# Reworked kernel prologue: the first weight block carries three projection columns, its pieces follow the x tiles, and the first conv channel's gating is issued earlier

A Trainium2 kernel in Tile, reviewed for correctness before it was run.

## The reference

~~~python
import jax, jax.numpy as jnp
from jax import lax
import numpy as np
D_MODEL = 2048
BATCH = 1
SEQ = 512
DEPTH = 1
GRID_W = 64
MIX_DIM = D_MODEL
CONV_DIM = MIX_DIM // 2
NA_HEADS = 16
NA_HEAD_DIM = 64
NA_DIM = NA_HEADS * NA_HEAD_DIM
CONV_K = 31
WIN_H = 8
WIN_W = 16
IN_COLS = 2 * CONV_DIM + 3 * NA_DIM
D_FF = 5632
FFN_K = 3
EPS = 1e-6
kernel_name = "hybrid_conformer_conv_natten_convffn"
def rms_norm(x, g):
    xf = x.astype(jnp.float32)
    y = xf * lax.rsqrt(jnp.mean(xf * xf, axis=-1, keepdims=True) + EPS)
    return (y * g.astype(jnp.float32)).astype(x.dtype)
def layer_norm(x, g, b):
    xf = x.astype(jnp.float32)
    mu = jnp.mean(xf, axis=-1, keepdims=True)
    var = jnp.mean(jnp.square(xf - mu), axis=-1, keepdims=True)
    y = (xf - mu) * lax.rsqrt(var + EPS)
    return (y * g.astype(jnp.float32) + b.astype(jnp.float32)).astype(x.dtype)
def depthwise_conv(x, w, b):
    k = w.shape[0]
    c = x.shape[-1]
    y = lax.conv_general_dilated(
        x, w[:, None, :].astype(x.dtype), window_strides=(1,),
        padding=[(k // 2, k // 2)], dimension_numbers=("NWC", "WIO", "NWC"),
        feature_group_count=c)
    return y + b.astype(x.dtype)
def conformer_conv(u_val, u_gate, dw_w, dw_b, ln_g, ln_b):
    h = u_val * jax.nn.sigmoid(u_gate)
    h = depthwise_conv(h, dw_w, dw_b)
    h = layer_norm(h, ln_g, ln_b)
    return jax.nn.silu(h)
def neighborhood_attention(q, k, v, rpb):
    b, s, h, dh = q.shape
    rows = s // GRID_W
    kh = min(WIN_H, rows)
    kw = WIN_W
    qg = q.reshape(b, rows, GRID_W, h, dh) * (dh ** -0.5)
    kg = k.reshape(b, rows, GRID_W, h, dh)
    vg = v.reshape(b, rows, GRID_W, h, dh)
    cols = np.arange(GRID_W)
    col_start = np.clip(cols - kw // 2, 0, GRID_W - kw)
    col_idx = col_start[:, None] + np.arange(kw)[None, :]
    dc = col_idx - cols[:, None] + (WIN_W - 1)
    rpb_cols = rpb[:, :, dc].astype(jnp.float32)
    def row_block(r):
        rs = jnp.clip(r - kh // 2, 0, rows - kh)
        k_rows = lax.dynamic_slice_in_dim(kg, rs, kh, axis=1)
        v_rows = lax.dynamic_slice_in_dim(vg, rs, kh, axis=1)
        k_win = k_rows[:, :, col_idx]
        v_win = v_rows[:, :, col_idx]
        q_row = lax.dynamic_index_in_dim(qg, r, axis=1, keepdims=False)
        scores = jnp.einsum("bchd,bicjhd->bchij", q_row, k_win).astype(jnp.float32)
        dr = rs + jnp.arange(kh) - r + (WIN_H - 1)
        bias = rpb_cols[:, dr]
        scores = scores + jnp.transpose(bias, (2, 0, 1, 3))[None]
        p = jax.nn.softmax(scores.reshape(b, GRID_W, h, kh * kw), axis=-1)
        p = p.reshape(b, GRID_W, h, kh, kw).astype(v.dtype)
        return jnp.einsum("bchij,bicjhd->bchd", p, v_win)
    out = lax.map(row_block, jnp.arange(rows))
    return jnp.transpose(out, (1, 0, 2, 3, 4)).reshape(b, s, h * dh)
def setup_inputs(seed: int = 0) -> dict:
    key = jax.random.key(seed)
    ks = jax.random.split(key, 18)
    L = DEPTH
    def nrm(k, shape, scale):
        return jax.random.normal(k, shape, jnp.float32) * scale
    return {
        "x": nrm(ks[0], (BATCH, SEQ, D_MODEL), 1.0),
        "attn_norm_g": 1.0 + nrm(ks[1], (L, D_MODEL), 0.02),
        "w_in": nrm(ks[2], (L, D_MODEL, IN_COLS), D_MODEL ** -0.5),
        "conv_dw_w": nrm(ks[3], (L, CONV_K, CONV_DIM), CONV_K ** -0.5),
        "conv_dw_b": nrm(ks[4], (L, CONV_DIM), 0.02),
        "conv_ln_g": 1.0 + nrm(ks[5], (L, CONV_DIM), 0.02),
        "conv_ln_b": nrm(ks[6], (L, CONV_DIM), 0.02),
        "rpb": nrm(ks[7], (L, NA_HEADS, 2 * WIN_H - 1, 2 * WIN_W - 1), 0.1),
        "conv_out_g": 1.0 + nrm(ks[8], (L, CONV_DIM), 0.02),
        "na_out_g": 1.0 + nrm(ks[9], (L, NA_DIM), 0.02),
        "w_out": nrm(ks[10], (L, MIX_DIM, D_MODEL), MIX_DIM ** -0.5),
        "ffn_norm_g": 1.0 + nrm(ks[11], (L, D_MODEL), 0.02),
        "w_up": nrm(ks[12], (L, D_MODEL, 2 * D_FF), D_MODEL ** -0.5),
        "ffn_dw_w": nrm(ks[13], (L, FFN_K, 2 * D_FF), FFN_K ** -0.5),
        "ffn_dw_b": nrm(ks[14], (L, 2 * D_FF), 0.02),
        "w_down": nrm(ks[15], (L, D_FF, D_MODEL), D_FF ** -0.5),
        "final_norm_g": 1.0 + nrm(ks[16], (D_MODEL,), 0.02),
    }
def reference(x, attn_norm_g, w_in, conv_dw_w, conv_dw_b, conv_ln_g, conv_ln_b,
              rpb, conv_out_g, na_out_g, w_out, ffn_norm_g, w_up, ffn_dw_w,
              ffn_dw_b, w_down, final_norm_g):
    b, s, _ = x.shape
    split_pts = [CONV_DIM, 2 * CONV_DIM, 2 * CONV_DIM + NA_DIM, 2 * CONV_DIM + 2 * NA_DIM]
    for l in range(DEPTH):
        xn = rms_norm(x, attn_norm_g[l])
        proj = jnp.einsum("bsd,dc->bsc", xn, w_in[l])
        u_val, u_gate, q, k, v = jnp.split(proj, split_pts, axis=-1)
        y_conv = conformer_conv(u_val, u_gate, conv_dw_w[l], conv_dw_b[l],
                                conv_ln_g[l], conv_ln_b[l])
        heads = lambda t: t.reshape(b, s, NA_HEADS, NA_HEAD_DIM)
        y_na = neighborhood_attention(heads(q), heads(k), heads(v), rpb[l])
        mixed = jnp.concatenate([rms_norm(y_conv, conv_out_g[l]),
                                 rms_norm(y_na, na_out_g[l])], axis=-1)
        x = x + jnp.einsum("bsc,cd->bsd", mixed, w_out[l])
        xn = rms_norm(x, ffn_norm_g[l])
        up = jnp.einsum("bsd,df->bsf", xn, w_up[l])
        up = depthwise_conv(up, ffn_dw_w[l], ffn_dw_b[l])
        gate, val = jnp.split(up, 2, axis=-1)
        x = x + jnp.einsum("bsf,fd->bsd", jax.nn.silu(gate) * val, w_down[l])
    return rms_norm(x, final_norm_g)
_drawn_inputs = setup_inputs
def setup_inputs(seed=0):
    import zlib
    import numpy as np
    out = dict(_drawn_inputs(seed))
    spreads = {}
    factors = {'conv_dw_b': 2.711,
     'conv_ln_g': 4.234,
     'conv_ln_b': 4.912,
     'conv_out_g': 5.575,
     'na_out_g': 5.259,
     'ffn_norm_g': 5.03,
     'ffn_dw_b': 5.051,
     'final_norm_g': 2.902}
    for name, (base, spread) in spreads.items():
        noise = np.random.default_rng([zlib.crc32(name.encode()), seed]).standard_normal(out[name].shape)
        drawn = base * np.exp(spread * noise) if base else spread * noise
        out[name] = __import__('jax').numpy.asarray(drawn.astype(out[name].dtype))
    for name, factor in factors.items():
        out[name] = (out[name] * factor).astype(out[name].dtype)
    return out
~~~

## The kernel before

This version passed the check below.

~~~python
from contextlib import ExitStack, contextmanager
import numpy as np
import concourse.bass as bass
import concourse.tile as tile
from concourse import mybir
from concourse.masks import make_identity
from concourse._compat import with_exitstack
F32 = mybir.dt.float32
F32R = mybir.dt.float32r
AF = mybir.ActivationFunctionType
ALU = mybir.AluOpType
AX = mybir.AxisListType
P = 128
D = 2048
S = 512
GW = 64
CONV = 1024
HEADS = 16
DH = 64
NA = 1024
CK = 31
WH = 8
WW = 16
FF = 5632
EPS = 1e-6
KD = D // P
NC_ = CONV // P
NP_ = HEADS // 2
NF = FF // P
U = 8
PAD = CK // 2
KW = 32
BLK = 16
NB = GW // BLK
KC0 = [0, 8, 24, 32]
H = S // 2
NK = NF // 2
KEEP = 4
NT = 75
NR = 9
AHEAD = 3
FAR = 8
NW = 4
WARM = 11
SOONER = 100
TAPS = 4
NEG = -1.0e30
TURN = (3, 2, 4, 5, 1, 0, 6)
FIRST = (3, 5, 0)
TURN2 = (3, 0, 4, 1, 2, 6, 5)
Q = D // 2 // S
TAIL = 4
ROW = 2048
ORDER = "aaaqqaqaaaqqaqqq"
NORM_AT = 5
RA_AFTER = 5
PCOLS = [("g1", KD), ("dww", NC_ * CK), ("dwb", NC_), ("lng", NC_), ("lnb", NC_), ("cog", NC_),
         ("nag", NC_), ("g2", KD), ("fww", 2 * NF * 3), ("fwb", 2 * NF)]
POFF = {}
_o = 0
for _n, _w in PCOLS:
    POFF[_n] = _o
    _o += _w
NPAR = _o
@with_exitstack
def layer(ctx: ExitStack, tc: tile.TileContext, xT, xn, w_0, w_in, w_out, w_up, w_down, par, tab, g3, out):
    nc = tc.nc
    consts = ctx.enter_context(tc.tile_pool(name="consts", bufs=1))
    wpool = ctx.enter_context(tc.tile_pool(name="w", bufs=3))
    tp = ctx.enter_context(tc.tile_pool(name="t", bufs=NT))
    sm = ctx.enter_context(tc.tile_pool(name="sm", bufs=2))
    dram = ctx.enter_context(tc.tile_pool(name="dram", bufs=1, space=bass.MemoryType.DRAM))
    psm = ctx.enter_context(tc.tile_pool(name="psm", bufs=3, space=bass.MemoryType.PSUM))
    psa = ctx.enter_context(tc.tile_pool(name="psa", bufs=1, space=bass.MemoryType.PSUM))
    @contextmanager
    def shifted(by):
        at = tc.cur_priority
        tc.cur_priority = max(at + by, 0)
        yield
        tc.cur_priority = at + (tc.cur_priority - max(at + by, 0))
    def t2(name, dt=F32):
        return tp.tile([P, S], dt, tag="t2k", name=name)
    def t4(shape, name):
        return wpool.tile(shape, F32, tag="raw", name=name, bufs=NR)
    prm = consts.tile([P, NPAR], F32, name="prm")
    g1 = consts.tile([P, KD], F32, name="g1")
    nc.scalar.dma_start(g1, par[:, :KD])
    cuts = (0, 1, 2, 4, 8, 12, 16)
    first = []
    for k0, k1 in zip(cuts[:3], cuts[1:4]):
        first.append(t2("we")[:, :2 * (k1 - k0) * P])
        nc.scalar.dma_start(first[-1], w_0[:, 2 * k0 * P:2 * k1 * P])
    def pc(name, i):
        o = POFF[name] + i
        return prm[:, o:o + 1]
    ones_r = consts.tile([P, P], F32R, name="ones")
    ones = ones_r.bitcast(F32)
    nc.vector.memset(ones, 1.0)
    idle = t2("idle")
    nc.scalar.activation(idle[:, :1], ones[:, :1], AF.Sqrt)
    ps = psm.tile([P, S], F32, tag="mm", name="warm")
    for _ in range(WARM):
        nc.tensor.matmul(ps[:, :P], ones, ones, start=True, stop=True)
    ident = consts.tile([P, P], F32, name="ident")
    make_identity(nc, ident)
    def raw_unit(src, n):
        raw = t4([P, U * P], "raw")
        return raw, nc.sync.dma_start(raw[:, :n], src)
    def parts(raw, n):
        hi = wpool.tile([P, U * P], F32R, tag="whi", name="whi", bufs=NW)
        lo = wpool.tile([P, U * P], F32R, tag="wlo", name="wlo", bufs=NW)
        i = nc.scalar.activation(hi[:, :n], raw[:, :n], AF.Copy)
        j = nc.vector.tensor_sub(lo[:, :n], raw[:, :n], hi[:, :n].bitcast(F32))
        with tc.issue_after(j.ins), shifted(600):
            for _ in range(min(len(taps), TAPS)):
                taps.pop(0)()
        return hi, lo, i, j
    def unit(src, n):
        return parts(raw_unit(src, n)[0], n)[:2]
    tight, taps = [], []
    def mm3(ps, w, wk, mh, ml, start, stop, more=False):
        hi, lo = w[:2]
        a = slice(wk * P, (wk + 1) * P)
        i = nc.tensor.matmul(ps, hi[:, a], mh, start=start, stop=False, skip_group_check=more)
        if tight:
            pin(i)
        nc.tensor.matmul(ps, hi[:, a], ml, start=False, stop=False, skip_group_check=more)
        return nc.tensor.matmul(ps, lo[:, a], mh, start=False, stop=stop, skip_group_check=more)
    def group(ps, ws, ms, first, last):
        for k, ((hi, _, wk), (mh, ml)) in enumerate(zip(ws, ms)):
            hi = hi[:, wk * P:(wk + 1) * P]
            nc.tensor.matmul(ps, hi, mh, start=first and k == 0, stop=False)
            nc.tensor.matmul(ps, hi, ml, start=False, stop=False)
        for k, ((_, lo, wk), (mh, _)) in enumerate(zip(ws, ms)):
            i = nc.tensor.matmul(ps, lo[:, wk * P:(wk + 1) * P], mh, start=False, stop=last and k == len(ws) - 1)
        return i
    steps, asteps = [], []
    def tick(behind):
        for todo in (steps, asteps):
            while todo:
                try:
                    with tc.issue_after(behind.ins):
                        next(todo[0])
                    break
                except StopIteration:
                    todo.pop(0)
    plan, made = [], []
    def weights():
        at = weights.at
        weights.at += 1
        for i in range(at, min(at + 1 + FAR, len(plan))):
            if i in sums:
                sums.pop(i)()
        while len(made) < min(at + 1 + AHEAD, len(plan)):
            made.append(plan[len(made)]())
        return made[at]
    weights.at = 0
    sums = {}
    A11, A12, A21, A22 = range(4)
    wsum = {c: [dram.tile([P, U * P], F32, name=f"ws{c}_{k}") for k in range(NK)] for c in (1, 2, 4, 6)}
    jobs = [(c, k) for c in (1, 4, 2, 6) for k in range(NK)]
    open_job = []
    def behind(i, ins):
        tc.add_manual_dep(i.ins, ins.ins.name,
                          mybir.DependencyInfo(mybir.DependencyClass.Sync, mybir.DependencyReason.DATA),
                          reason="behind")
    def sum_ahead(ins):
        job = jobs.pop(0) if jobs else None
        if job:
            c, k = job
            a = {1: w_down[k, A22], 2: w_down[k, A21], 4: wsum[1][k], 6: wsum[4][k]}[c]
            behind(nc.gpsimd.dma_start(wsum[c][k], a), ins)
        if open_job:
            c, k = open_job.pop()
            nc.gpsimd.dma_start(wsum[c][k], w_down[k, {1: A21, 2: A11, 4: A11, 6: A12}[c]], accum_op=ALU.add,
                                max_dma_last_dim=ROW)
        if job:
            open_job.append(job)
    def split(src, g, name):
        h, l = t2(name + "h", F32R), t2(name + "l", F32R)
        nc.scalar.activation(h, src, AF.Copy, scale=g)
        nc.vector.scalar_tensor_tensor(l, src, g, h.bitcast(F32), op0=ALU.mult, op1=ALU.subtract)
        return h, l
    def sum_sq(acc, src, first, to=slice(0, S)):
        if first:
            nc.scalar.activation(acc, src, AF.Square)
        else:
            q = t2("sq")[:, to]
            nc.scalar.activation(q, src, AF.Square)
            nc.vector.tensor_add(acc, acc, q)
    def stat():
        if where:
            return psa.tile([P, S], F32, tag="tr", name="st", bufs=2)
        return psa.tile([P, 2, S], F32, tag="sc", name="st")[:, 0]
    where = []
    def root_steps(sums, n, name):
        v, r, y = (sm.tile([P, S // P], F32, tag="rs" + c, name="rs" + c) for c in "vry")
        h = sm.tile([P, S // P], F32R, tag="rsh", name="rsh")
        nc.vector.tensor_scalar(v, sums, 1.0 / n, EPS, op0=ALU.mult, op1=ALU.add)
        nc.scalar.activation(r, v, AF.Sqrt)
        nc.vector.tensor_mul(y, r, r)
        nc.vector.tensor_add(y, y, v)
        nc.vector.reciprocal(y, y)
        nc.vector.scalar_tensor_tensor(y, y, 2.0, r, op0=ALU.mult, op1=ALU.mult)
        nc.vector.tensor_copy(h, y)
        nc.vector.tensor_sub(v, y, h.bitcast(F32))
        dg = [t2("dg", F32R) for _ in range(2)]
        for d, x in zip(dg, (h.bitcast(F32), v)):
            for i in range(S // P):
                nc.vector.tensor_scalar(d[:, i * P:(i + 1) * P], ident, x[:, i:i + 1], None, op0=ALU.mult)
        yield
        ps = stat()
        for i in range(2):
            nc.tensor.matmul(ps, ones_r, dg[i], start=i == 0, stop=i == 1)
        res = t2(name)
        nc.scalar.activation(res, ps, AF.Copy)
        return res
    def rsqrt_steps(acc, n, name):
        ps = stat()
        for i in range(S // P):
            nc.tensor.matmul(ps[:, i:i + 1], acc[:, i * P:(i + 1) * P], ones[:, 0:1], start=True, stop=True)
        return (yield from root_steps(ps[:, :S // P], n, name))
    xs, x1 = [], []
    pin = tc.keep_in_program_order
    def split_x(k, x):
        h, l = t2("xh", F32R), t2("xl", F32R)
        pin(nc.scalar.activation(h, x, AF.Copy, scale=g1[:, k:k + 1]))
        pin(nc.vector.scalar_tensor_tensor(l, x, g1[:, k:k + 1], h.bitcast(F32), op0=ALU.mult, op1=ALU.subtract))
        xs.append((h, l))
    def piece(raw, k0, k1):
        if k1 - k0 > 2:
            raw, i = raw_unit(w_0[:, 2 * k0 * P:2 * k1 * P], 2 * (k1 - k0) * P)
            pin(i)
            w = parts(raw, 2 * (k1 - k0) * P)
        else:
            w = t2("weh", F32R)[:, :2 * (k1 - k0) * P], t2("wel", F32R)[:, :2 * (k1 - k0) * P]
            w += nc.scalar.activation(w[0], raw, AF.Copy), nc.vector.tensor_sub(w[1], raw, w[0].bitcast(F32))
        pin(w[2])
        pin(w[3])
        return k0, k1, w[0], w[1]
    pieces, early = [], []
    for k in range(2):
        x = t2("x")
        pin(nc.sync.dma_start(x, xT[0][:, k * S:(k + 1) * S]))
        split_x(k, x)
        pieces.append(piece(first[k], k, k + 1))
    for p, at in ((1, 2), (2, 3), (3, 0), (4, 4), (5, 0), (6, 5), (7, 0)):
        x = t4([P, 2 * S], "x")
        pin(nc.sync.dma_start(x, xT[p]))
        for k in range(2):
            split_x(2 * p + k, x[:, k * S:(k + 1) * S])
        if at:
            pieces.append(piece(first[2] if at == 2 else None, cuts[at], cuts[at + 1]))
    squares = sm.tile([P, S // P, 2], F32, tag="ss", name="ss")
    for u in range(2):
        raw, i = raw_unit(w_in[NC_ + 1, :, u * U * P:(u + 1) * U * P], U * P)
        pin(i)
        for t in range(2 * u, 2 * u + 2):
            for i in range(2):
                x = t4([P, D // 2], "xn")
                pin(nc.sync.dma_start(x, xn[t * P:(t + 1) * P, i * D // 2:(i + 1) * D // 2]))
                if t == 2 * u and i == 0:
                    w = parts(raw, U * P)
                    pin(w[2])
                    pin(w[3])
                    early.append(w[:2])
                pin(nc.scalar.activation(x, x, AF.Square, accum_out=squares[:, t, i:i + 1]))
    last = pin(nc.sync.dma_start(prm, par))
    for i in range(6):
        plan.append(lambda i=i: early[i - 4] if i > 3 else None)
    a_, q_ = iter(range(NC_)), iter(range(NP_))
    for step in ORDER:
        i = next(a_ if step == "a" else q_)
        for n in ((NC_ + i, i) if step == "a" else (2 * NC_ + j * NP_ + i for j in range(3))):
            for u in range(KD // U):
                plan.append(lambda n=n, u=u: unit(w_in[n, :, u * U * P:(u + 1) * U * P], U * P))
    del plan[6:12]
    for half in range(2):
        for d in range(KD):
            plan.append(lambda half=half, d=d: unit(w_out[half, d], U * P))
    rstd, late = [], []
    def stats1():
        for _ in range(3):
            yield
        sums = sm.tile([P, S // P], F32, tag="s1", name="s1")
        nc.vector.tensor_reduce(sums, squares, axis=AX.X, op=ALU.add)
        rstd.append((yield from root_steps(sums, D, "rstd1")))
    steps.append(stats1())
    def project(n):
        ps = psm.tile([P, S], F32, tag="mm", name="pj")
        for u in range(KD // U):
            w = weights()
            m = group(ps, [(*w, k) for k in range(U)], xs[u * U:(u + 1) * U], u == 0, u == KD // U - 1)
            tick(m)
            if weights.at > 6 and weights.at % 2:
                sum_ahead(m)
            while late:
                late.pop()()
        return ps
    ys, ypair = [], []
    def glu(i):
        pg, pv = project(NC_ + i), project(i)
        late.append(lambda: gated(i, pg, pv))
    def first_glu():
        two = [psa.tile([P, S], F32, tag="tr", name="pj", bufs=2) for _ in range(2)]
        for n, (k0, k1, hi, lo) in enumerate(pieces):
            if n > 1:
                weights()
            for k in range(k0, k1):
                for x in range(2):
                    for i, ps in enumerate(two):
                        o = (2 * (k - k0) + i) * P
                        nc.tensor.matmul(ps, hi[:, o:o + P], xs[k][x], start=k == x == 0, stop=False)
            for k in range(k0, k1):
                for i, ps in enumerate(two):
                    o = (2 * (k - k0) + i) * P
                    m = nc.tensor.matmul(ps, lo[:, o:o + P], xs[k][0], start=False, stop=k == KD - 1)
            if n > 1:
                tick(m)
        late.append(lambda: gated(0, *two))
    def gated(i, pg, pv):
        g = t2("gate")
        nc.vector.tensor_mul(g, pg, rstd[0])
        nc.scalar.activation(g, g, AF.Sigmoid)
        nc.vector.tensor_mul(g, g, rstd[0])
        h = t2("ch")
        nc.vector.tensor_mul(h, pv, g)
        if i % 2 == 0:
            ypair.append(t4([P, 2, S], "y"))
        y = ypair[-1][:, i % 2]
        def tap(j):
            o = POFF["dww"] + i * CK + j
            a, b = max(PAD - j, 0), S + min(PAD - j, 0)
            if j == PAD:
                nc.vector.tensor_scalar(y, h, prm[:, o:o + 1], pc("dwb", i), op0=ALU.mult, op1=ALU.add)
            else:
                nc.vector.scalar_tensor_tensor(y[:, a:b], h[:, a + j - PAD:b + j - PAD], prm[:, o:o + 1], y[:, a:b],
                                               op0=ALU.mult, op1=ALU.add)
        taps.extend(lambda j=j: tap(j) for j in [PAD] + [j for j in range(CK) if j != PAD])
        ys.append(y)
    ma, ra = [], []
    def group_a():
        yield
        while taps:
            yield
        acc = t2("acc")
        nc.vector.tensor_add(acc, ys[0], ys[1])
        for i in range(2, NC_):
            nc.vector.tensor_add(acc, acc, ys[i])
        yield
        ps = psa.tile([P, 2, S], F32, tag="sc", name="st")[:, 0]
        nc.tensor.matmul(ps, ones, acc, start=True, stop=True)
        mu = t2("mu")
        nc.vector.tensor_scalar(mu, ps, 1.0 / CONV, None, op0=ALU.mult)
        acc = t2("acc")
        for i in range(NC_):
            nc.vector.tensor_sub(ys[i], ys[i], mu)
            sum_sq(acc, ys[i], i == 0)
        yield
        yield
        r = yield from rsqrt_steps(acc, CONV, "rln")
        acc = t2("acc")
        for i in range(NC_):
            nc.vector.tensor_mul(ys[i], ys[i], r)
            nc.scalar.activation(ys[i], ys[i], AF.Silu, scale=pc("lng", i), bias=pc("lnb", i))
            ma.append(split(ys[i], pc("cog", i), "ma"))
        for i in range(NC_):
            sum_sq(acc, ys[i], i == 0)
        for _ in range(RA_AFTER):
            yield
        ra.append((yield from rsqrt_steps(acc, CONV, "ra")))
    mb, rb = [], []
    acc_na = t2("accna")
    def grid(t, c0, w):
        return t.rearrange("p (r c) -> p r c", c=GW)[:, :, c0:c0 + w]
    def qkv(p):
        got = []
        for j, nm in enumerate("qkv"):
            ps = project(2 * NC_ + j * NP_ + p)
            if nm == "q":
                t = t2(nm)
                by = "p (r b c) -> p r b c"
                nc.vector.tensor_mul(t.rearrange("p (b r c) -> p r b c", b=NB, r=WH),
                                     ps.rearrange(by, b=NB, r=WH), rstd[0].rearrange(by, b=NB, r=WH))
            elif nm == "k":
                t = t2(nm)
                nc.vector.tensor_mul(t, ps, rstd[0])
            else:
                t = [t2("vw").rearrange("p (b k) -> p b k", b=2) for _ in range(NB // 2)]
                for b in range(NB):
                    nc.vector.tensor_mul(t[b // 2][:, b % 2].rearrange("p (r c) -> p r c", c=KW), grid(ps, KC0[b], KW),
                                         grid(rstd[0], KC0[b], KW))
            got.append(t)
        return got
    def attend(p, q, k, v):
        hps = [slice(j * DH, (j + 1) * DH) for j in range(2)]
        vt = []
        for half in range(2):
            ps = psa.tile([P, 4, P], F32, tag="tr", name="trv", bufs=2)
            for c in range(4):
                nc.tensor.transpose(ps[:, c, :], v[half][:, c // 2, c % 2 * P:(c % 2 + 1) * P], ident)
            t = t2("vt").rearrange("p (c k) -> p c k", c=4)
            nc.scalar.activation(t, ps, AF.Copy)
            vt.append(t)
        po = psa.tile([P, S], F32, tag="po", name="po")
        soft = []
        def scores(b0, both, more=False):
            for i in range(2):
                b = b0 + i
                for j, hp in enumerate(hps):
                    m = nc.tensor.matmul(both[j][:, i, :], q[hp, b * P:(b + 1) * P], grid(k, KC0[b], KW)[hp],
                                         start=True, stop=True)
                    if more or i or j:
                        pin(m)
        def softmax(both):
            two = tabs.pop(0)
            for j in range(2):
                tb = two[:, j]
                s = t2("s").rearrange("p (i k) -> p i k", i=2)
                nc.vector.scalar_tensor_tensor(s, both[j], DH ** -0.5, tb, op0=ALU.mult, op1=ALU.add)
                nm = sm.tile([P, 2], F32, tag="nm", name="nm")
                nc.vector.tensor_reduce(nm, s, axis=AX.X, op=ALU.max, negate=True)
                su = sm.tile([P, 2], F32, tag="su", name="su")
                for i in range(2):
                    nc.scalar.activation(s[:, i], s[:, i], AF.Exp, bias=nm[:, i:i + 1], accum_out=su[:, i:i + 1])
                nc.vector.reciprocal(su, su)
                for i in range(2):
                    nc.scalar.activation(s[:, i], s[:, i], AF.Copy, scale=su[:, i:i + 1])
                soft.append(s)
        pts = []
        def turn(two, more=False):
            for j in range(2):
                s, ps = soft.pop(0), two[j]
                for i in range(2):
                    for ch in range(2):
                        m = nc.tensor.transpose(ps[:, 2 * i + ch, :], s[:, i, ch * P:(ch + 1) * P], ident)
                        if more or i or j or ch:
                            pin(m)
                pt = t2("pt").rearrange("p (c k) -> p c k", c=4)
                with shifted(-SOONER):
                    nc.scalar.activation(pt, ps, AF.Copy)
                pts.append(pt)
        def values(b0, more=False):
            for i in range(2):
                b = b0 + i
                for ch in range(2):
                    for j in (1, 0):
                        hp = hps[j]
                        m = nc.tensor.matmul(grid(po, b * BLK, BLK)[hp], vt[b // 2][:, 2 * (b % 2) + ch, hp],
                                             pts[b0 + j][:, 2 * i + ch, :], start=(ch == 0), stop=(ch == 1))
                        if more or (i, ch, j) != (0, 0, 1):
                            pin(m)
        tabs = []
        def table(b0):
            tb = t4([P, 2, 2, 2 * P], "tab")
            i = nc.sync.dma_start(tb, tab[2 * p:2 * p + 2, :, b0 // 2:b0 // 2 + 2].rearrange("h p k c -> p h k c"))
            if p == 0:
                pin(i)
            tabs.append(tb)
        table(0)
        table(2)
        yield
        both = psa.tile([P, 2, 2, 2 * P], F32, tag="sc", name="sc")
        both = [both[:, j] for j in range(2)]
        more = [psa.tile([P, 2, 2 * P], F32, tag="tr", name="sc", bufs=2) for _ in range(2)]
        scores(0, both)
        scores(2, more, True)
        softmax(both)
        softmax(more)
        yield
        yield
        both = psa.tile([P, 2, 4, P], F32, tag="sc", name="trp")
        turn([both[:, j] for j in range(2)])
        yield
        turn([psa.tile([P, 4, P], F32, tag="tr", name="trp", bufs=2) for _ in range(2)])
        yield
        values(0)
        values(2, True)
        ao = t2("ao")
        nc.scalar.activation(ao, po, AF.Copy)
        mb.append(split(ao, pc("nag", p), "mb"))
        sum_sq(acc_na, ao, p == 0)
        yield
    p, n = -1, 0
    for step in ORDER:
        if step == "a":
            if n < 2:
                with tc.issue_after(last.ins):
                    glu(n) if n else first_glu()
            else:
                glu(n)
            n += 1
            continue
        p += 1
        steps.append(attend(p, *qkv(p)))
        if p == NORM_AT:
            asteps.append(group_a())
    x2 = []
    for d in range(KD):
        xk = t2("x2")
        nc.sync.dma_start(xk, xT[d // 2][:, d % 2 * S:(d % 2 + 1) * S])
        x2.append(xk)
    def out_half(m, read):
        for d in range(KD):
            w = weights()
            ps = psm.tile([P, S], F32, tag="mm", name="po2")
            i = group(ps, [(*w, k) for k in range(U)], m, True, True)
            tick(i)
            if d % 3 == 0:
                sum_ahead(i)
            read(d, ps)
    wait = []
    def norm_b():
        rb.append((yield from rsqrt_steps(acc_na, NA, "rna")))
    def read_a(d, ps):
        wait.append((d, ps))
        while ra and wait:
            d, ps = wait.pop(0)
            t = t2("oa")
            nc.vector.tensor_mul(t, ps, ra[0])
            nc.vector.tensor_add(x2[d], x2[d], t)
    steps.append(norm_b())
    assert len(ma) == NC_
    out_half(ma, read_a)
    assert not steps and not asteps and not wait
    acc2 = t2("acc2")
    xt = dram.tile([S // P, P, D], F32, name="xt")
    comb = [[] for _ in range(7)]
    def halves(src, c):
        t = t2("xc", F32R)
        nc.scalar.activation(t[:, :H], src, AF.Copy)
        nc.vector.tensor_sub(t[:, H:], src, t[:, :H].bitcast(F32))
        comb[c].append(t)
    def turned(d):
        ps = psa.tile([P, S // P, P], F32, tag="tr", name="trx", bufs=2)
        for t in range(S // P):
            nc.tensor.transpose(ps[:, t, :], x2[d][:, t * P:(t + 1) * P], ident)
        r = t2("xt").rearrange("p (t k) -> p t k", t=S // P)
        nc.scalar.activation(r, ps, AF.Copy, scale=1.0 if d < KD // 2 else -1.0)
        nc.scalar.dma_start(xt[:, :, d * P:(d + 1) * P].rearrange("t p k -> p t k"), r)
    def after(d, ps):
        t = t2("oa")
        nc.vector.tensor_mul(t, ps, rb[0])
        nc.vector.tensor_add(x2[d], x2[d], t)
        t = t2("b")
        nc.scalar.activation(t, x2[d], AF.Copy, scale=pc("g2", d))
        bs[d % 2] = t[:, :H], t[:, H:]
        if d % 2 == 0:
            return
        (b11, b12), (b21, b22) = bs
        t, u = t2("t"), t2("t")
        t1, t2_, t3, t4_ = t[:, :H], t[:, H:], u[:, :H], u[:, H:]
        halves(b11, 3)
        nc.vector.tensor_sub(t3, b22, b12)
        halves(t3, 2)
        nc.vector.tensor_sub(t1, b11, b12)
        nc.vector.scalar_tensor_tensor(t2_, b22, -1.0, t1, op0=ALU.mult, op1=ALU.subtract)
        halves(t2_, 4)
        halves(b21, 5)
        halves(t1, 1)
        nc.vector.scalar_tensor_tensor(t4_, t2_, -1.0, b21, op0=ALU.mult, op1=ALU.subtract)
        halves(t4_, 0)
        halves(b22, 6)
        for i in (d - 1, d):
            sum_sq(acc2, x2[i], i == 0)
        for i in (d - 2, d - 1):
            if i >= 0:
                turned(i)
    bs = [None, None]
    rstd2 = []
    fwn = consts.tile([P, 3 * NF], F32, name="fwn")
    nc.vector.tensor_scalar(fwn, prm[:, POFF["fww"] + 3 * NF:POFF["fww"] + 6 * NF], -1.0, None, op0=ALU.mult)
    def stats2():
        rstd2.append((yield from rsqrt_steps(acc2, D, "rstd2")))
        turned(KD - 1)
    def factors(f, at):
        def load(q):
            a["q", q] = raw_unit(w_up[f, q], U * P)[0]
            return a["q", q]
        def summed(c, q1, q2):
            a[c] = raw_unit(w_up[f, q1], U * P)[0]
            nc.gpsimd.dma_start(a[c], w_up[f, q2], accum_op=ALU.add)
        def make(c):
            if c in plain and ("q", plain[c]) not in a:
                load(plain[c])
            if c in plain:
                return a["q", plain[c]]
            if c == 1:
                return a[1]
            if c == 4:
                add(a[2], a[2], load(A22))
            elif c == 6:
                add(a[2], a[2], a["q", A12])
            return a[2]
        a = {}
        plain = {0: A22, 3: A11, 5: A12}
        sums[at + TURN.index(2)] = lambda: summed(2, A21, A11)
        sums[at + TURN.index(1)] = lambda: summed(1, A22, A21)
        return [lambda c=c: parts(make(c), U * P)[:2] for c in TURN]
    add = nc.vector.tensor_add
    for f in range(NF):
        plan.extend(factors(f, len(plan)))
    order2 = [*range(NK - KEEP // 2, NK), *range(NK - KEEP // 2)]
    def unit2(c, k):
        return unit(wsum[c][k] if c in wsum else w_down[k, {0: A22, 3: A11, 5: A12}[c]], U * P)
    for c in TURN2:
        for k in order2:
            plan.append(lambda c=c, k=k: (unit2(c, k), pre.pop(0) if pre else operand(c, k)))
    out_half(mb, after)
    where.append(1)
    steps.append(stats2())
    pa = psa.tile([P, 2, S], F32, tag="sc", name="pu")[:, 0]
    pe = psa.tile([P, S], F32, tag="po", name="pu")
    pd_, pb, pc_ = (psm.tile([P, S], F32, tag="mm", name="pu") for _ in range(3))
    for x in (pe, pd_, pb):
        nc.tensor.matmul(x, comb[3][0][:, :P], comb[3][0], start=True, stop=True)
    def up(f, done):
        def product(c, ps, more):
            hi, lo = wt = weights()
            if c == 2:
                for k in range(U):
                    m = comb[c][k]
                    i = mm3(ps[:, :H], wt, k, m[:, :H], m[:, H:], k == 0, k == U - 1)
            else:
                turns = [(part, n, k) for part, n in ((lo, H), (hi, S))[::-1 if c in FIRST else 1]
                         for k in range(U)]
                if f == 0 and c == 3:
                    turns.sort(key=lambda a: a[2])
                for j, (part, n, k) in enumerate(turns):
                    i = nc.tensor.matmul(ps[:, :n], part[:, k * P:(k + 1) * P], comb[c][k][:, :n],
                                         start=j == 0 and not more, stop=j == 2 * U - 1, skip_group_check=more)
                    if j == 0 and tight:
                        pin(i)
            tick(i)
            done(TURN.index(c), i)
        def copied(to, ps):
            with shifted(-100):
                nc.scalar.activation(to, ps, AF.Copy)
        def folded(to, ps):
            nc.scalar.activation(to, ps[..., H:], AF.Copy)
            add(to, to, ps[..., :H])
        product(3, pa, False)
        tight[:] = [1] * (f > 0)
        copied(pd_, pa)
        product(2, pc_, False)
        w = t2("w")[:, :H]
        nc.scalar.activation(w, pc_[:, :H], AF.Copy)
        product(4, pa, True)
        copied(pe, pa)
        product(5, pd_, True)
        g = t2("g")
        folded(g[:, :H], pd_)
        product(1, pa, True)
        copied(pb, pa)
        product(0, pe, True)
        v = t2("vl")
        by = v.rearrange("p (i t) -> p i t", i=2)
        folded(by[:, 1], pa)
        folded(by[:, 0], pe)
        add(by, by, w.unsqueeze(1).broadcast_to([P, 2, H]))
        product(6, pb, True)
        folded(g[:, H:], pb)
        return g, v
    def conv3(a, n):
        y = t2("uy")
        o = POFF["fww"] + 3 * n
        w, o = (prm, o) if n < NF else (fwn, o - POFF["fww"] - 3 * NF)
        nc.scalar.activation(y, a, AF.Identity, scale=w[:, o + 1:o + 2], bias=pc("fwb", n))
        nc.vector.scalar_tensor_tensor(y[:, 1:], a[:, :S - 1], w[:, o:o + 1], y[:, 1:], op0=ALU.mult, op1=ALU.add)
        nc.vector.scalar_tensor_tensor(y[:, :S - 1], a[:, 1:], w[:, o + 2:o + 3], y[:, :S - 1],
                                       op0=ALU.mult, op1=ALU.add)
        return y
    hs = [None] * NF
    hd = [dram.tile([P, S], F32, name=f"h{f}") for f in range(NF - KEEP)]
    def hidden(f, done):
        g, v = up(f, done)
        def finish():
            nc.vector.tensor_mul(g, g, rstd2[0])
            a = conv3(g, f)
            yield
            nc.vector.tensor_mul(v, v, rstd2[0])
            b = conv3(v, NF + f)
            yield
            nc.scalar.activation(a, a, AF.Silu)
            nc.vector.tensor_mul(a, a, b)
            if f < NF - KEEP:
                nc.sync.dma_start(hd[f], a)
            else:
                hs[f] = a
        if f == NF - 1:
            steps.append(finish())
        else:
            for _ in finish():
                pass
    def operand(c, k):
        if c in (3, 5, 6):
            src = hs[2 * k + (c != 3)][:, H if c == 6 else 0:][:, :H]
        else:
            (b11, b12), (b21, b22) = ((hs[i][:, :H], hs[i][:, H:]) for i in (2 * k, 2 * k + 1))
            t = t2("hc")
            src, m = t[:, :H], t[:, H:]
            if c == 2:
                nc.vector.tensor_sub(src, b22, b12)
            elif c == 1:
                nc.vector.tensor_sub(src, b11, b12)
            else:
                nc.vector.tensor_sub(m, b11, b12)
                nc.vector.scalar_tensor_tensor(src, b22, -1.0, m, op0=ALU.mult, op1=ALU.subtract)
                if c == 0:
                    nc.vector.scalar_tensor_tensor(src, src, -1.0, b21, op0=ALU.mult, op1=ALU.subtract)
        t = t2("ho", F32R)
        nc.scalar.activation(t[:, :H], src, AF.Copy)
        nc.vector.tensor_sub(t[:, H:], src, t[:, :H].bitcast(F32))
        return t
    back = [f for p in range(2) for f in range(p, NF - KEEP, 2)]
    pre = []
    def again(at, i):
        if at in (1, 3):
            pre.extend(operand(TURN2[0], k) for k in order2[len(pre):KEEP // 2 + (at > 1)])
        for _ in range(6):
            if back:
                f = back.pop(0)
                hs[f] = t2("h")
                behind(nc.gpsimd.dma_start(hs[f], hd[f]), i)
    def paced(at, i):
        if at == 3:
            sum_ahead(i)
    for f in range(NF):
        hidden(f, again if f == NF - 1 else paced)
    assert not jobs and not open_job and not back
    tight.clear()
    def four(first):
        if first:
            b = psa.tile([P, 2, S], F32, tag="sc", name="pd2")
            return [b[:, 0], b[:, 1]] + [psa.tile([P, S], F32, tag="tr", name="pd", bufs=2) for _ in range(2)]
        return [psm.tile([P, S], F32, tag="mm", name="pd") for _ in range(3)] + [psa.tile([P, S], F32, tag="po",
                                                                                         name="pd")]
    def product2(c, ps, more):
        def feed(got, banks, start, stop):
            for kind in range(3):
                for i in banks:
                    t, d = divmod(i, Q)
                    d = slice(d * S, (d + 1) * S)
                    for j, ((wh, wl), h) in enumerate(got):
                        o = H if kind == 1 else 0
                        w = wl if kind == 2 else wh
                        m = nc.tensor.matmul(ps[i], h[:, o + t * P:o + (t + 1) * P], w[:, d],
                                             start=start and not more and kind == 0 and j == 0,
                                             stop=stop and kind == 2 and j == len(got) - 1, skip_group_check=more)
            return m
        n = NK - TAIL if c == TURN2[-1] else NK
        for j in range(n):
            tick(feed([weights()], range(2 * Q), j == 0, j == NK - 1))
        if n < NK:
            got = [weights() for _ in range(NK - n)]
            assert not steps
            for i in range(2 * Q):
                feed(got, [i], False, True)
                yield i
    def rest(th, dh):
        r = []
        for i in range(2 * Q):
            t, d = divmod(i, Q)
            x = t2("xr")
            o = (Q * dh + d) * S
            nc.sync.dma_start(x, xt[2 * th + t][:, o:o + S])
            r.append(x)
        return r
    gs = []
    def factors3():
        for d in range(2 * Q):
            gs.append(t2("g3"))
            nc.sync.dma_start(gs[d], g3[:, d * S:(d + 1) * S])
            yield
        for g in gs[Q:]:
            nc.vector.tensor_scalar(g, g, -1.0, None, op0=ALU.mult)
            yield
    sq = [sm.tile([P, 2, 2 * Q], F32, tag="sq", name="sq") for _ in range(2)]
    def taken(x, ps):
        for a, b in zip(x, ps):
            add(a, a, b)
            yield
    def ready(x, ps, th, dh, only=range(2 * Q), fused=()):
        for i in only:
            t, d = divmod(i, Q)
            o = d + Q * (1 - dh)
            d += Q * dh
            add(x[i], x[i], ps[i])
            q = t2("sq")
            nc.scalar.activation(q, x[i], AF.Square, accum_out=sq[th][:, t, o:o + 1])
            if i not in fused:
                nc.vector.tensor_mul(x[i], x[i], gs[d])
            yield
    def all_but_one(th, t):
        m = sm.tile([P, 1], F32, tag="nm", name="rsm")
        nc.vector.tensor_reduce(m, sq[th][:, t, :2 * Q - 1], axis=AX.X, op=ALU.add)
        nc.vector.tensor_scalar(m, m, 1.0 / D, EPS, op0=ALU.mult, op1=ALU.add)
        return m
    def write(th, t, ys, most=None, fused=()):
        most = most or all_but_one(th, t)
        v, r, y = (sm.tile([P, 1], F32, tag="rs" + c, name="rs" + c) for c in "vry")
        last = sq[th][:, t, 2 * Q - 1:]
        nc.scalar.activation(r, last, AF.Sqrt, scale=1.0 / D, bias=most)
        nc.vector.tensor_scalar(v, last, 1.0 / D, most, op0=ALU.mult, op1=ALU.add)
        nc.vector.scalar_tensor_tensor(v, r, r, v, op0=ALU.mult, op1=ALU.add)
        nc.vector.reciprocal(v, v)
        nc.vector.tensor_scalar(y, v, r, 2.0, op0=ALU.mult, op1=ALU.mult)
        for d in reversed(range(Q)):
            for dh in range(2):
                i = t * Q + d
                x = ys[dh][i]
                if dh:
                    nc.scalar.activation(x, x, AF.Copy, scale=y)
                elif i in fused:
                    nc.vector.scalar_tensor_tensor(x, x, y, gs[d], op0=ALU.mult, op1=ALU.mult)
                else:
                    nc.vector.tensor_scalar(x, x, y, None, op0=ALU.mult)
                o = (Q * dh + d) * S
                (nc.scalar if dh else nc.sync).dma_start(out[(2 * th + t) * P:(2 * th + t + 1) * P, o:o + S], x)
                yield
    def run(c, ps, more):
        for _ in product2(c, ps, more):
            pass
    def then(*g):
        for x in g:
            yield from x
    a = four(True)
    run(3, a, False)
    e3 = rest(0, 0)
    steps.append(taken(e3, a))
    b = four(False)
    run(0, b, False)
    e0 = rest(0, 1)
    steps += [taken(e0, b), factors3()]
    run(4, a, True)
    e4 = rest(1, 0)
    steps.append(taken(e4, a))
    b = four(False)
    run(1, b, False)
    e1 = rest(1, 1)
    steps.append(taken(e1, b))
    run(2, a, True)
    steps += [ready(e0, a, 0, 1), ready(e1, a, 1, 1)]
    run(6, b, True)
    steps += [ready(e4, b, 1, 0), write(1, 0, (e4, e1)), write(1, 1, (e4, e1))]
    a = four(True)
    fused = [i for i in range(2 * Q) if i % Q == Q - 1]
    for i in product2(5, a, False):
        with shifted(-100):
            for _ in ready(e3, a, 0, 0, (i,), fused):
                pass
            if i % Q == Q - 2:
                most = all_but_one(0, i // Q)
        if i % Q == Q - 1:
            for _ in write(0, i // Q, (e3, e0), most, fused):
                pass
def _cols(a):
    return np.asarray(a).reshape(-1, P).T
def _units(w):
    k, n = w.shape
    return w.reshape(k // P, P, n // P, P).transpose(2, 1, 0, 3).reshape(n // P, P, k)
def kernel(**inputs):
    import concourse.bacc as bacc
    from concourse.bass_utils import run_bass_kernel_spmd
    a = {n: np.asarray(v) for n, v in inputs.items()}
    xT = np.ascontiguousarray(a["x"][0].T.reshape(KD // 2, 2, P, S).transpose(0, 2, 1, 3)).reshape(KD // 2, P, 2 * S)
    w_in = np.ascontiguousarray(_units(a["w_in"][0]))
    w_0 = np.ascontiguousarray(np.stack([w_in[NC_].reshape(P, KD, P), w_in[0].reshape(P, KD, P)], 2)).reshape(P, -1)
    wo = a["w_out"][0]
    w_out = np.stack([_units(wo[:CONV]), _units(wo[CONV:])])
    w_up = _units(a["w_up"][0])
    w_down = np.ascontiguousarray(a["w_down"][0].reshape(NK, 2, P, 2, U * P).transpose(0, 3, 1, 2, 4)
                                  .reshape(NK, 4, P, U * P))
    wu = w_up.reshape(2, NF, P, KD // 2, 2, P).transpose(1, 0, 4, 2, 3, 5).reshape(NF, 4, P, U * P)
    w_up = np.ascontiguousarray(wu)
    par = np.concatenate([
        _cols(a["attn_norm_g"][0]),
        a["conv_dw_w"][0].T.reshape(NC_, P, CK).transpose(1, 0, 2).reshape(P, -1),
        _cols(a["conv_dw_b"][0]), _cols(a["conv_ln_g"][0]), _cols(a["conv_ln_b"][0]),
        _cols(a["conv_out_g"][0]), _cols(a["na_out_g"][0]), _cols(a["ffn_norm_g"][0]),
        a["ffn_dw_w"][0].T.reshape(2 * NF, P, 3).transpose(1, 0, 2).reshape(P, -1),
        _cols(a["ffn_dw_b"][0])], axis=1)
    g3 = np.ascontiguousarray(np.broadcast_to(a["final_norm_g"], (P, D)))
    rpb = a["rpb"][0]
    qr, qc = np.divmod(np.arange(P), BLK)
    kr, kc = np.divmod(np.arange(2 * P), KW)
    tab = np.full((HEADS, 3, P, 2 * P), NEG, rpb.dtype)
    for kind, b in ((0, 0), (1, 1), (2, 3)):
        c = b * BLK + qc[:, None]
        k = KC0[b] + kc[None, :]
        start = np.clip(c - WW // 2, 0, GW - WW)
        q_, k_ = np.nonzero((k >= start) & (k < start + WW))
        tab[:, kind, q_, k_] = rpb[:, kr[k_] - qr[q_] + WH - 1, (k - c)[q_, k_] + WW - 1]
    tab = np.ascontiguousarray(tab.transpose(0, 2, 1, 3))
    arrays = {"xT": xT, "xn": np.ascontiguousarray(a["x"][0]), "w_0": w_0, "w_in": w_in,
              "w_out": w_out, "w_up": w_up, "w_down": w_down,
              "par": np.ascontiguousarray(par), "tab": tab, "g3": g3}
    nc = bacc.Bacc("TRN2", target_bir_lowering=False, num_devices=1, dynamic_dma_scratch_size=1024)
    args = [nc.dram_tensor(f"in_{n}", v.shape, mybir.dt.from_np(v.dtype), kind="ExternalInput").ap()
            for n, v in arrays.items()]
    out = nc.dram_tensor("out_T", (S, D), F32, kind="ExternalOutput").ap()
    with tile.TileContext(nc) as tc:
        layer(tc, *args, out)
    r = run_bass_kernel_spmd(nc, [{f"in_{n}": v for n, v in arrays.items()}], core_ids=[0])
    return np.asarray(r.results[0]["out_T"])[None]
~~~

## The change

The opening matmuls now feed three output columns (gate 0, value 0 and gate 1) from each x tile as it arrives, so the tensor engine has more work per loaded byte. `w_0` is repacked to three blocks per contraction tile and loaded in small pieces interleaved with x on the sync queue. The row squares for the first RMS norm are spread among those loads, so `rstd` is ready by the end of `first_glu` and channel block 0 can be gated at once. `glu(1)` then needs only its value column, whose two raw units are prefetched.

~~~diff
--- before.py
+++ after.py
@@ -84,13 +84,8 @@
         return wpool.tile(shape, F32, tag="raw", name=name, bufs=NR)
     prm = consts.tile([P, NPAR], F32, name="prm")
     g1 = consts.tile([P, KD], F32, name="g1")
     nc.scalar.dma_start(g1, par[:, :KD])
-    cuts = (0, 1, 2, 4, 8, 12, 16)
-    first = []
-    for k0, k1 in zip(cuts[:3], cuts[1:4]):
-        first.append(t2("we")[:, :2 * (k1 - k0) * P])
-        nc.scalar.dma_start(first[-1], w_0[:, 2 * k0 * P:2 * k1 * P])
     def pc(name, i):
         o = POFF[name] + i
         return prm[:, o:o + 1]
     ones_r = consts.tile([P, P], F32R, name="ones")
@@ -226,62 +221,69 @@
         h, l = t2("xh", F32R), t2("xl", F32R)
         pin(nc.scalar.activation(h, x, AF.Copy, scale=g1[:, k:k + 1]))
         pin(nc.vector.scalar_tensor_tensor(l, x, g1[:, k:k + 1], h.bitcast(F32), op0=ALU.mult, op1=ALU.subtract))
         xs.append((h, l))
-    def piece(raw, k0, k1):
-        if k1 - k0 > 2:
-            raw, i = raw_unit(w_0[:, 2 * k0 * P:2 * k1 * P], 2 * (k1 - k0) * P)
+    def piece(k0, k1):
+        n = 3 * (k1 - k0) * P
+        src = w_0[:, 3 * k0 * P:3 * k1 * P]
+        if n > S:
+            raw, i = raw_unit(src, n)
             pin(i)
-            w = parts(raw, 2 * (k1 - k0) * P)
+            w = parts(raw, n)
         else:
-            w = t2("weh", F32R)[:, :2 * (k1 - k0) * P], t2("wel", F32R)[:, :2 * (k1 - k0) * P]
-            w += nc.scalar.activation(w[0], raw, AF.Copy), nc.vector.tensor_sub(w[1], raw, w[0].bitcast(F32))
-        pin(w[2])
-        pin(w[3])
+            raw = t2("we")[:, :n]
+            pin(nc.sync.dma_start(raw, src))
+            w = t2("weh", F32R)[:, :n], t2("wel", F32R)[:, :n]
+            pin(nc.scalar.activation(w[0], raw, AF.Copy) if k0 else nc.vector.tensor_copy(w[0], raw))
+            pin(nc.vector.tensor_sub(w[1], raw, w[0].bitcast(F32)))
+        for i in w[2:]:
+            pin(i)
         return k0, k1, w[0], w[1]
+    squares = sm.tile([P, S // P, 2], F32, tag="ss", name="ss")
+    def square(t, i):
+        x = t4([P, D // 2], "xn")
+        pin(nc.sync.dma_start(x, xn[t * P:(t + 1) * P, i * D // 2:(i + 1) * D // 2]))
+        pin(nc.scalar.activation(x, x, AF.Square, accum_out=squares[:, t, i:i + 1]))
     pieces, early = [], []
+    todo = [(t, i) for t in range(S // P) for i in range(2)]
     for k in range(2):
         x = t2("x")
         pin(nc.sync.dma_start(x, xT[0][:, k * S:(k + 1) * S]))
+        if k == 0:
+            pieces.append(piece(0, 1))
         split_x(k, x)
-        pieces.append(piece(first[k], k, k + 1))
-    for p, at in ((1, 2), (2, 3), (3, 0), (4, 4), (5, 0), (6, 5), (7, 0)):
+        if k:
+            pieces.append(piece(1, 2))
+    for p in range(1, KD // 2):
         x = t4([P, 2 * S], "x")
         pin(nc.sync.dma_start(x, xT[p]))
         for k in range(2):
             split_x(2 * p + k, x[:, k * S:(k + 1) * S])
-        if at:
-            pieces.append(piece(first[2] if at == 2 else None, cuts[at], cuts[at + 1]))
-    squares = sm.tile([P, S // P, 2], F32, tag="ss", name="ss")
+        pieces.append(piece(2 * p, 2 * p + 2))
+        if p > 2:
+            square(*todo.pop(0))
     for u in range(2):
-        raw, i = raw_unit(w_in[NC_ + 1, :, u * U * P:(u + 1) * U * P], U * P)
+        raw, i = raw_unit(w_in[1, :, u * U * P:(u + 1) * U * P], U * P)
         pin(i)
-        for t in range(2 * u, 2 * u + 2):
-            for i in range(2):
-                x = t4([P, D // 2], "xn")
-                pin(nc.sync.dma_start(x, xn[t * P:(t + 1) * P, i * D // 2:(i + 1) * D // 2]))
-                if t == 2 * u and i == 0:
-                    w = parts(raw, U * P)
-                    pin(w[2])
-                    pin(w[3])
-                    early.append(w[:2])
-                pin(nc.scalar.activation(x, x, AF.Square, accum_out=squares[:, t, i:i + 1]))
+        early.append(raw)
+        while len(todo) > 2 * (1 - u):
+            square(*todo.pop(0))
     last = pin(nc.sync.dma_start(prm, par))
     for i in range(6):
-        plan.append(lambda i=i: early[i - 4] if i > 3 else None)
+        plan.append(lambda i=i: parts(early[i - 4], U * P)[:2] if i > 3 else None)
     a_, q_ = iter(range(NC_)), iter(range(NP_))
     for step in ORDER:
         i = next(a_ if step == "a" else q_)
         for n in ((NC_ + i, i) if step == "a" else (2 * NC_ + j * NP_ + i for j in range(3))):
             for u in range(KD // U):
                 plan.append(lambda n=n, u=u: unit(w_in[n, :, u * U * P:(u + 1) * U * P], U * P))
-    del plan[6:12]
+    del plan[6:14]
     for half in range(2):
         for d in range(KD):
             plan.append(lambda half=half, d=d: unit(w_out[half, d], U * P))
     rstd, late = [], []
     def stats1():
-        for _ in range(3):
+        for _ in range(2):
             yield
         sums = sm.tile([P, S // P], F32, tag="s1", name="s1")
         nc.vector.tensor_reduce(sums, squares, axis=AX.X, op=ALU.add)
         rstd.append((yield from root_steps(sums, D, "rstd1")))
@@ -296,29 +298,32 @@
                 sum_ahead(m)
             while late:
                 late.pop()()
         return ps
-    ys, ypair = [], []
+    ys, ypair, gate = [], [], []
     def glu(i):
-        pg, pv = project(NC_ + i), project(i)
+        pg = gate.pop() if gate else project(NC_ + i)
+        pv = project(i)
         late.append(lambda: gated(i, pg, pv))
     def first_glu():
-        two = [psa.tile([P, S], F32, tag="tr", name="pj", bufs=2) for _ in range(2)]
+        three = [psa.tile([P, S], F32, tag="tr", name="pj", bufs=2) for _ in range(2)]
+        three.append(psm.tile([P, S], F32, tag="mm", name="pj"))
         for n, (k0, k1, hi, lo) in enumerate(pieces):
-            if n > 1:
+            if n > 4:
                 weights()
             for k in range(k0, k1):
                 for x in range(2):
-                    for i, ps in enumerate(two):
-                        o = (2 * (k - k0) + i) * P
+                    for i, ps in enumerate(three):
+                        o = (3 * (k - k0) + i) * P
                         nc.tensor.matmul(ps, hi[:, o:o + P], xs[k][x], start=k == x == 0, stop=False)
             for k in range(k0, k1):
-                for i, ps in enumerate(two):
-                    o = (2 * (k - k0) + i) * P
+                for i, ps in enumerate(three):
+                    o = (3 * (k - k0) + i) * P
                     m = nc.tensor.matmul(ps, lo[:, o:o + P], xs[k][0], start=False, stop=k == KD - 1)
-            if n > 1:
+            if n > 4:
                 tick(m)
-        late.append(lambda: gated(0, *two))
+        gate.append(three[2])
+        gated(0, *three[:2])
     def gated(i, pg, pv):
         g = t2("gate")
         nc.vector.tensor_mul(g, pg, rstd[0])
         nc.scalar.activation(g, g, AF.Sigmoid)
@@ -864,9 +869,9 @@
     from concourse.bass_utils import run_bass_kernel_spmd
     a = {n: np.asarray(v) for n, v in inputs.items()}
     xT = np.ascontiguousarray(a["x"][0].T.reshape(KD // 2, 2, P, S).transpose(0, 2, 1, 3)).reshape(KD // 2, P, 2 * S)
     w_in = np.ascontiguousarray(_units(a["w_in"][0]))
-    w_0 = np.ascontiguousarray(np.stack([w_in[NC_].reshape(P, KD, P), w_in[0].reshape(P, KD, P)], 2)).reshape(P, -1)
+    w_0 = np.ascontiguousarray(np.stack([w_in[i].reshape(P, KD, P) for i in (NC_, 0, NC_ + 1)], 2)).reshape(P, -1)
     wo = a["w_out"][0]
     w_out = np.stack([_units(wo[:CONV]), _units(wo[CONV:])])
     w_up = _units(a["w_up"][0])
     w_down = np.ascontiguousarray(a["w_down"][0].reshape(NK, 2, P, 2, U * P).transpose(0, 3, 1, 2, 4)
~~~

## The check

The check is the build for the chip, then a run in the instruction-level simulator with its race detector on. The run must end, and the outputs must be finite and agree with the reference within bounds. The ways it can end:

A. it passes
B. a data race: two accesses to the same memory (SBUF, PSUM or DRAM) that nothing orders, a PSUM bank conflict among them
C. a semaphore race: a wait that different increments can meet, or an increment or clear that is not ordered with a wait and can change what the wait sees
D. deadlock or hang: instructions wait on each other for ever, whether the build finds the cycle, the simulator stops, or the run times out
E. NaN or inf turns up in an output or on the way
F. wrong values: finite, but they differ from the reference by more than the check allows
G. a read of memory that was never written or still holds another tile's data, or an access out of bounds
H. the build refuses the kernel: no space, an operand or instruction that the hardware rules do not allow, or a check of the builder such as low-precision accumulation
I. the chip stops the program with an error

## The review, before the run

**Layout.** The host stacks `w_in[i]` for `(NC_, 0, NC_ + 1)` on axis 2, giving 3·128 columns per k, or 6144 in all. `piece` reads `w_0[:, 3 * k0 * P:3 * k1 * P]`, and `first_glu` uses `o = (3 * (k - k0) + i) * P`. The largest offset is 640, so the last read ends at 768, which is exactly `n` for a two-k piece. The unwritten tail of a `whi`/`wlo` tile is never read. `three[0]`, `three[1]` and `three[2]` are gate 0, value 0 and gate 1. `gated(0, *three[:2])` and `gate.append(three[2])` match that, and the prefetched `w_in[1]` is value 1.

**Plan indices.** There are 9 pieces, so `n > 4` makes four `weights()` calls and consumes the four `None` entries. Entries 4 and 5 are the two `early` units, used by `project(1)`. `del plan[6:14]` removes all eight entries of steps 0 and 1. The projection plan is 6+80−8 = 78 entries, against 4+2+24+48 = 78 calls. Later phases therefore stay aligned, and `sums` keys use `len(plan)` after the deletion.

**`rstd[0]` before use.** The four ticks meet two yields in `stats1`, then the yield in `root_steps`, then completion. `rstd` is filled on the tick for n = 8, just before `gated(0, ...)`. All eight squares are traced earlier: five in the p loop, one at u = 0 and two at u = 1.

**Job counts.** `sum_ahead` runs for odd `weights.at` from 7 to 77, which is 36 times. It runs 12 more times in `out_half` and 43 in `paced`, 91 in total. The 88 jobs need 89 calls to drain, so `assert not jobs and not open_job and not back` holds. One call was lost and two remain spare.

**Taps and `ma`.** At four taps per `parts`, the backlog empties by call 61, where block 7 adds 31. Those are gone at call 69. `group_a` starts at call 67 and fills `ma` at tick 73, before the last projection call at 78. The assertions around `out_half` hold as before.

**Slots, the least trusted place.** Seven pieces now take `whi`/`wlo` before any of their matmuls is traced, with `NW = 4`. The fifth pinned copy (k 10–11) waits for the matmuls of k 2–3. Those need only earlier x splits, earlier pieces and free PSUM banks, and they are not pinned. The sixth and seventh wait on k 4–5 and k 6–7. The early units wait on k 8–9 and k 10–11. Every edge points backwards. The old version already wrote a fifth tile ahead of the traced readers.

The `raw` tag has 9 slots. The two early tiles stay live until their `parts`, leaving seven for x, piece and xn tiles. Each of those is freed by pinned ACT/DVE work that depends on nothing later. Tile `y` for pair 0 is first written after `plan[7]`'s raw tile. It needs `rstd`, the sums of gate 0 and value 0, and `prm`, none of which needs a later raw slot.

**PSUM.** Two `tr` banks and one `mm` bank accumulate separate groups, each started once at k = x = 0 and stopped at the last lo matmul. `three[2]` holds one of three `mm` slots until `gated(1)`, called within `project(10)`. `project(10)` takes the third slot and `project(2)` waits for that read. This closes without a cycle. `rstd1` uses `sc`.

**Operands and space.** `nc.vector.tensor_copy(w[0], raw)` into F32R has a precedent in `root_steps`, and lo is the residual against what was stored. The two-tuple `w` makes `w[2:]` empty, so nothing is pinned twice. Tags and buffer counts are unchanged, and fewer `t2k` tiles are live early. Tile orders all accesses through tracked tiles, and the pins and `issue_after` edges add ordering only.

Chances: A 91%, B 1%, C 1%, D 3%, E 0.5%, F 1.5%, G 0.5%, H 1%, I 0.5%.

Forecast: A.

## The result

The version passed the check.

## An earlier try

An earlier version of this change deadlocked:

~~~text
DeadlockException: Deadlock detected!
  line 907, in kernel: with tile.TileContext(nc) as tc:
~~~

From that version to this one:

~~~diff
--- before.py
+++ after.py
@@ -233,10 +233,10 @@
             raw = t2("we")[:, :n]
             pin(nc.sync.dma_start(raw, src))
             w = t2("weh", F32R)[:, :n], t2("wel", F32R)[:, :n]
-            i = nc.scalar.activation(w[0], raw, AF.Copy) if k0 else nc.vector.tensor_copy(w[0], raw)
-            w += i, nc.vector.tensor_sub(w[1], raw, w[0].bitcast(F32))
-        pin(w[2])
-        pin(w[3])
+            pin(nc.scalar.activation(w[0], raw, AF.Copy) if k0 else nc.vector.tensor_copy(w[0], raw))
+            pin(nc.vector.tensor_sub(w[1], raw, w[0].bitcast(F32)))
+        for i in w[2:]:
+            pin(i)
         return k0, k1, w[0], w[1]
     squares = sm.tile([P, S // P, 2], F32, tag="ss", name="ss")
     def square(t, i):
~~~

## Why

**Trace order and pin order.** This is where the runs decide. The earlier try differs only in the small-piece branch and in the pin calls after it. There the copy and the `tensor_sub` were both traced first, and `pin(w[2])` and `pin(w[3])` came afterwards. It ended in `Deadlock detected!` at the exit of `tile.TileContext`, before any simulation.

The version before the change used that same order and passed; its copy ran on ScalarE and its subtraction on VectorE. The change gives piece 0 `nc.vector.tensor_copy(w[0], raw)`, so both instructions now sit on VectorE. In code order the copy comes first and the subtraction second. The subtraction waits for the copy, since it reads `w[0]`.

In the earlier try the copy was pinned when the subtraction was already the newest VectorE instruction. If `keep_in_program_order` ties its argument to what its engine has traced so far, the copy then also waited for the subtraction, which closes a cycle of two. The body of that function is not printed, so this is an inference. It fits the rest of the code: that copy is the only instruction pinned after a later one on its own engine had been traced. The passing form pins each instruction as it is made, and `for i in w[2:]:` pins only what `parts` returned. Those two run on different engines, and `taps` is still empty while the pieces are traced.

**`rstd[0]`.** `gated(0, *three[:2])` now runs inside `first_glu`. With nine pieces, `if n > 4:` gives four ticks: two yields of `stats1`, the yield of `root_steps`, then its end. Leaving `range(3)` would have left `rstd` empty at that line, a Python index error while tracing (not run).

**Plan alignment.** `first_glu` makes four `weights()` calls, and `project(1)` takes entries 4 and 5. `del plan[6:14]` removes the eight entries of steps 0 and 1. Left at `6:12`, the next gate projection would have received value-1 units, so its sums would be wrong (not run).

**Layout.** The host stacks `(NC_, 0, NC_ + 1)`, and the kernel indexes `o = (3 * (k - k0) + i) * P`. A two-k piece is 768 columns, inside the 1024 of a raw or `whi` tile.

**Slots.** Seven pieces take `whi`/`wlo` with `NW = 4` before any of their matmuls is traced. The fifth write waits for the matmuls on k 2–3. Those need splits and pieces that come earlier in code and PSUM banks that nothing later holds, so the waits point backwards. Of the nine `raw` slots, the two `early` tiles hold two until their `parts`.

**PSUM.** The three groups sit in three banks: two `tr` and one `mm`. Each starts once at `k == x == 0`. `three[2]`, `project(1)` and `project(10)` fill the three `mm` slots. `gated(1)`, run from `late` inside `project(10)`, frees two before `project(2)` needs one.

**Accumulating DMA jobs.** There are 36 + 12 + 43 = 91 calls against the 89 needed, so the assertion on `jobs` holds with two to spare.

**Not settled.** The message names no instructions. No run of the new prologue pins late with piece 0's copy back on ScalarE, so the engine's part rests on comparison with the older version. No timing is shown either.

## On a chip

Piece 0's `tensor_sub` now reads what the VectorE instruction just before it in code wrote; the Trainium skill's page "VectorE: DVE Perf Modes" says that queue order alone does not make such a read safe, so a chip run rests on the wait Tile derives from the tracked tile. Whether the chip rounds the F32R copy as the simulator does, and whether the new prologue is faster, rests on nothing shown.

## The review in hindsight

The forecast was right. The counts carried it: four ticks filling `rstd` before `gated(0, ...)`, 78 plan entries against 78 calls, 91 job calls against 89, and every `whi`/`wlo` wait pointing backwards.

There is one real flaw. The review closed the pins with "the pins and `issue_after` edges add ordering only" and "so nothing is pinned twice". Both hold, but added ordering is what can make a cycle, and the earlier try shows that the moment of the pin decided between a deadlock and a pass. The review never compared the order in which instructions were traced with the order in which they were pinned, engine by engine. The diff showed the cue: for `k0 == 0` the copy moves to VectorE, next to a VectorE subtraction, and each is wrapped in `pin(...)` as it is made. The review named slots as the least trusted place, while the deadlock shown went away with a change to pin calls alone.

## What to carry to other kernels

When an edit moves an instruction to the engine of its neighbour, recheck every ordering call on both, because a sequence that was harmless across two engines may not be on one. Pin an instruction as soon as it is made: the form that pinned two VectorE instructions after both were traced deadlocked at build, and the form that pinned each at once passed. When work moves ahead of the generator steps that feed it, count ticks against yields and plan entries against calls again.
